# A change to a kernel

A Trainium2 kernel in raw Bass. Each change is traced through the code before it is run; then its result is given, and at the end why.

## The inputs

From the reference program:

~~~python
D_MODEL = 1024
BATCH = 1
SEQ = 2048
DEPTH = 1
DEC_BATCH = 1
DEC_SEQ = 64
PAST_LEN = 128
CHUNK = 64
EPS = 1e-6
NEG_INF = -1e30
MLA_HEADS = 8
MLA_NOPE = 64
MLA_ROPE = 32
MLA_V = 64
Q_LORA = 256
KV_LORA = 128
ROPE_BASE = 10000.0
MLA_SCALE = 1.0 / math.sqrt(MLA_NOPE + MLA_ROPE)
Q_BLOCK = 128
SWA_HEADS = 8
SWA_KV_HEADS = 2
SWA_GROUP = SWA_HEADS // SWA_KV_HEADS
SWA_HEAD_DIM = 64
WINDOW = 128
WIN_CHUNKS = WINDOW // CHUNK
SWA_SCALE = 1.0 / math.sqrt(SWA_HEAD_DIM)
N_BUCKETS = 32
MAX_DISTANCE = 128
D_FF = 2816
CONV_W = 3
MLA_WIDTH = MLA_HEADS * MLA_V
SWA_WIDTH = SWA_HEADS * SWA_HEAD_DIM
SWA_KV_WIDTH = SWA_KV_HEADS * SWA_HEAD_DIM
D_MIX = MLA_WIDTH + SWA_WIDTH
D_IN = Q_LORA + KV_LORA + MLA_ROPE + SWA_WIDTH + 2 * SWA_KV_WIDTH
IN_SPLIT_POINTS = (Q_LORA, Q_LORA + KV_LORA, Q_LORA + KV_LORA + MLA_ROPE,
                   Q_LORA + KV_LORA + MLA_ROPE + SWA_WIDTH,
                   Q_LORA + KV_LORA + MLA_ROPE + SWA_WIDTH + SWA_KV_WIDTH)
def setup_inputs(seed: int = 0) -> dict:
    key = jax.random.key(seed)
    ks = jax.random.split(key, 32)
    f32 = jnp.float32
    def nrm(k, shape, scale):
        return jax.random.normal(k, shape, f32) * scale
    def gain(k, n):
        return 1.0 + 0.05 * jax.random.normal(k, (DEPTH, n), f32)
    return {
        "x_prompt": nrm(ks[0], (BATCH, SEQ, D_MODEL), 1.0),
        "x_sample": nrm(ks[1], (DEC_BATCH, DEC_SEQ, D_MODEL), 1.0),
        "cache_mla_ckv": nrm(ks[2], (DEPTH, DEC_BATCH, PAST_LEN, KV_LORA), 1.0),
        "cache_mla_kpe": nrm(ks[3], (DEPTH, DEC_BATCH, PAST_LEN, MLA_ROPE), 1.0),
        "cache_swa_k": nrm(ks[4], (DEPTH, DEC_BATCH, WINDOW, SWA_KV_HEADS, SWA_HEAD_DIM), 1.0),
        "cache_swa_v": nrm(ks[5], (DEPTH, DEC_BATCH, WINDOW, SWA_KV_HEADS, SWA_HEAD_DIM), 1.0),
        "state_ffn_conv": nrm(ks[6], (DEPTH, DEC_BATCH, CONV_W - 1, 2 * D_FF), 1.0),
        "rel_bias": nrm(ks[7], (N_BUCKETS, SWA_HEADS), 0.2),
        "g_attn_pre": gain(ks[8], D_MODEL),
        "g_attn_post": gain(ks[9], D_MODEL),
        "g_ffn_pre": gain(ks[10], D_MODEL),
        "g_ffn_post": gain(ks[11], D_MODEL),
        "w_in": nrm(ks[12], (DEPTH, D_MODEL, D_IN), D_MODEL ** -0.5),
        "g_q": gain(ks[13], Q_LORA),
        "w_uq": nrm(ks[14], (DEPTH, Q_LORA, MLA_HEADS * (MLA_NOPE + MLA_ROPE)), Q_LORA ** -0.5),
        "g_kv": gain(ks[15], KV_LORA),
        "w_ukv": nrm(ks[16], (DEPTH, KV_LORA, MLA_HEADS * (MLA_NOPE + MLA_V)), KV_LORA ** -0.5),
        "swa_sinks": nrm(ks[17], (DEPTH, SWA_HEADS), 0.5),
        "w_out": nrm(ks[18], (DEPTH, D_MIX, D_MODEL), D_MIX ** -0.5),
        "w_up": nrm(ks[19], (DEPTH, D_MODEL, 2 * D_FF), D_MODEL ** -0.5),
        "conv_w": nrm(ks[20], (DEPTH, CONV_W, 2 * D_FF), CONV_W ** -0.5),
        "conv_b": nrm(ks[21], (DEPTH, 2 * D_FF), 0.01),
        "w_down": nrm(ks[22], (DEPTH, D_FF, D_MODEL), D_FF ** -0.5),
    }
def setup_inputs(seed=0):
    import zlib
    import numpy as np
    out = dict(_drawn_inputs(seed))
    spreads = {}
    factors = {'swa_sinks': 8.0, 'conv_b': 6.622}
    for name, (base, spread) in spreads.items():
        noise = np.random.default_rng([zlib.crc32(name.encode()), seed]).standard_normal(out[name].shape)
        drawn = base * np.exp(spread * noise) if base else spread * noise
        out[name] = __import__('jax').numpy.asarray(drawn.astype(out[name].dtype))
    for name, factor in factors.items():
        out[name] = (out[name] * factor).astype(out[name].dtype)
    return out
~~~

## The kernel

This version passes the check below. Parts that the changes do not touch are left out, as marked.

~~~python
from contextlib import ExitStack
import concourse.bass as bass
from concourse import mybir
ALU = mybir.AluOpType
ACT = mybir.ActivationFunctionType
F32 = mybir.dt.float32
F32R = mybir.dt.float32r
AX_X = mybir.AxisListType.X
P = 128
D_MODEL = 1024
SEQ = 2048
DEC = 64
PAST = 128
# ... lines 14 to 17 left out
NOPE = 64
ROPE = 32
V_DIM = 64
# ... lines 21 to 23 left out
MLA_SCALE = 1.0 / (NOPE + ROPE) ** 0.5
# ... lines 25 to 33 left out
KD = D_MODEL // P
KF = D_FF // P
BLOCKS = 5
TB = 424
TL = TOK - (BLOCKS - 1) * TB
TLP = TL - DEC
HALF = KF // 2
IN_TILES = 10
N_REL = WINDOW + 2 * CHUNK - 1
def project_inputs(nc, d):
    with ExitStack() as ctx:
        def sb(name, shape, dt=F32):
            return ctx.enter_context(nc.sbuf_tensor(name, shape, dt))
        def sem(name):
            return ctx.enter_context(nc.semaphore(name))
        SLOTS = 4
        RAWS = 2
        RING = 4
        NX = 24
        w_raw = sb("pi_w_raw", [P, RAWS, KD, P])
        w_hi = sb("pi_w_hi", [P, SLOTS, KD, P], F32R)
        w_lo = sb("pi_w_lo", [P, SLOTS, KD, P], F32R)
        x_raw = sb("pi_x_raw", [P, KD, TB])
        x_hi = sb("pi_x_hi", [P, 2, KD, TB], F32R)
        x_lo = sb("pi_x_lo", [P, 2, KD, TB], F32R)
        sq = sb("pi_sq", [P, 2, TB])
        zeros = sb("pi_zeros", [P, WINDOW])
        ones = sb("pi_ones", [P, P])
        ss = sb("pi_ss", [P, TB])
        rms = sb("pi_rms", [P, 2, TB])
# ... lines 64 to 70 left out
        gx = sb("pi_gx", [P, KD])
        eps_col = sb("pi_eps", [P, 1])
# ... lines 73 to 77 left out
        old_raw = sb("pi_old_raw", [P, PAST])
        old_hi = sb("pi_old_hi", [P, PAST], F32R)
        old_lo = sb("pi_old_lo", [P, PAST], F32R)
        turn = sb("pi_turn", [P, 2, TB])
        turned = sb("pi_turned", [P, 2, TB])
        ring = sb("pi_ring", [P, RING, 2, 512], F32R)
        acc = ctx.enter_context(nc.psum_tensor("pi_acc", [P, 2, 512], F32))
        st = ctx.enter_context(nc.psum_tensor("pi_st", [P, 2, 512], F32))
# ... lines 86 to 93 stand in the diff
        wx_hi_made = sem("pi_wx_hi_made")
        wx_split = sem("pi_wx_split")
        w_hi_made = sem("pi_w_hi_made")
        w_split = sem("pi_w_split")
        chunk_done = sem("pi_chunk_done")
        acc_free = sem("pi_acc_free")
        x_hi_made = sem("pi_x_hi_made")
        x_split = sem("pi_x_split")
        sq_made = sem("pi_sq_made")
        sq_added = sem("pi_sq_added")
        summed = [sem("pi_summed0"), sem("pi_summed1"), sem("pi_summed2")]
        rms_made = [sem("pi_rms0"), sem("pi_rms1"), sem("pi_rms2")]
# ... lines 106 to 125 left out
        block = ctx.enter_context(nc.Block())
        TILES = IN_TILES * BLOCKS
        def cols(b):
            return TB * b, TB if b < BLOCKS - 1 else TL
        PER = [("nope", i) for i in range(4)] + [("rope", g) for g in range(2)] + \
# ... lines 131 to 137 stand in the diff
            if b > 0:
                for e in after[j]:
                    one(b - 1, e)
        def last_expansions(one):
            for e in range(len(PER)):
                one(BLOCKS - 1, e)
            for e in range(len(OLD)):
                one(BLOCKS, e)
        def item(b, e):
            return PER[e] if b < BLOCKS else OLD[e]
# ... lines 148 to 151 left out
            return 10 * b + e + 1
        def width(b, e):
            kind, _ = item(b, e)
            if kind in ("value", "old value"):
                return (cols(b)[1] // 4 if kind == "value" else PAST), 512
# ... lines 157 to 169 stand in the diff
                if b >= 2:
                    sp.wait_ge(ex_free, bank(b - 2, 6))
                for g in range(4):
                    sp.dma_start(rope[32 * g:32 * g + 32, b % 2, :, 0:n],
                                 d["rope_rows"][:, :, col:col + n]).then_inc(rope_in[b % 2], 16)
            def head_cols(lo, hi):
                return d["w_head"][:, :, lo:hi].rearrange("h p c -> p h c")
            for t in range(RAWS, SLOTS + 1):
                load_w(t)
            sp.wait_ge(made, 2)
            sp.dma_start(d["k_scr"][:, 0:WINDOW], zeros[:, 0:WINDOW]).then_inc(tail_out, 16)
            load_rope(0)
            sp.dma_start(old_raw[:], d["cache_ckv"]).then_inc(old_in, 16)
            def wx(lo, hi):
# ... lines 184 to 196 stand in the diff
                kind, i = item(b, e)
                _, slot, _ = place(b, e)
                rows, n = width(b, e)
                if kind == "rope":
# ... lines 201 to 203 left out
                c0 = cols(b)[0] if b < BLOCKS else TOK
# ... lines 205 to 215 left out
            for b in range(BLOCKS):
                col, n = cols(b)
                last = b == BLOCKS - 1
                for j in range(IN_TILES):
                    g = j % 2
                    t = IN_TILES * b + j
# ... lines 222 to 237 stand in the diff
                        sp.wait_ge(staged, 6 * b + j - 3)
                    if 4 <= j < 8:
                        sp.dma_start(d["q_scr"][j - 4][:, col:col + n], stage[:, g, 0:n]).then_inc(stored[g], 16)
                    if j == 8:
# ... lines 242 to 244 left out
                    if last and j >= 8:
# ... lines 246 to 249 left out
                    if j == 5 and b >= 1 and not last:
                        load_rope(b + 1)
            last_expansions(keep)
            sp.wait_ge(kpe_stored, 16 * BLOCKS)
            sp.wait_ge(ckv_stored, 16 * BLOCKS)
            for g in range(2):
                sp.wait_ge(stored[g], 16 * 3 * BLOCKS)
            total = len(PER) * BLOCKS + len(OLD)
            for s in range(RING):
                sp.wait_ge(ring_out[s], 16 * len(range(s, total, RING)))
# ... lines 260 to 271 stand in the diff
                    act.wait_ge(rstd_made[1], b + 1)
                act.activation(rms[:, min(kind, 1), 0:n], st[:, min(kind, 1), 0:n], ACT.Sqrt, bias=eps_col[:, 0:1],
# ... lines 274 to 283 stand in the diff
                _, slot, uses = place(b, e)
                rows, n = width(b, e)
                if kind in ("value", "old value"):
                    return
                if uses:
                    act.wait_ge(ring_out[slot], 16 * uses)
                if kind == "rope":
                    act.wait_ge(turn_done, 2 * b + i + 1)
                    src = turned[:, i, 0:n]
                else:
# ... lines 294 to 311 stand in the diff
                for j in range(IN_TILES):
                    t = IN_TILES * b + j
                    if t + SLOTS - 1 < TILES and t > 0:
                        w_hi_of(t + SLOTS - 1)
                    if j == 0 and b > 0:
                        root(0, b, n, D_MODEL)
                    if 1 <= j <= KD and not last:
                        x_tile(b + 1, j - 1, 1 - par)
                    if j == 2:
# ... lines 321 to 333 stand in the diff
                            act.wait_ge(lat_done, 3 * b + m + 1)
                            act.activation(lat_hi[:, m, 0:n], lat[:, m, 0:n], ACT.Copy).then_inc(lat_hi_made, 1)
                    expansions(b, j, split_high)
            last_expansions(split_high)
        @block.gpsimd
        def _(pool):
# ... lines 340 to 360 stand in the diff
                dve.wait_ge(x_hi_made, 8 * b + k + 1)
                dve.scalar_tensor_tensor(out=x_lo[:, par, k], in0=x_raw[:, k, 0:TB], scalar=gx[:, k:k + 1],
                                         in1=x_hi[:, par, k].bitcast(F32), op0=ALU.mult,
                                         op1=ALU.subtract).then_inc(x_split, 1)
            def invert(kind, b, n):
                dve.wait_ge(rms_made[kind], b + 1)
                dve.reciprocal(rstd[:, min(kind, 1), 0:n], rms[:, min(kind, 1), 0:n]).then_inc(rstd_made[kind], 1)
                dve.wait_ge(rstd_made[kind], b + 1)
            def rope_low(b, i):
# ... lines 370 to 372 left out
                dve.tensor_tensor(ring[:, slot, 1, 0:w], turned[:, i, 0:w], ring[:, slot, 0, 0:w].bitcast(F32),
                                  ALU.subtract).then_inc(turn_lo, 1)
            def split_low(b, e):
# ... lines 376 to 385 left out
                if kind == "rope":
# ... lines 387 to 391 left out
                    for part in range(2):
                        dve.wait_ge(ex_done, first + part + 1)
                        dve.tensor_tensor(turn[:, part, 0:n], ex[:, (first + part) % 4, 0:n],
                                          rope[:, b % 2, part, 0:n], ALU.mult).then_inc(ex_free, 1)
# ... lines 396 to 401 left out
                dve.wait_ge(ring_hi, highs(b, e))
                dve.tensor_tensor(ring[0:rows, slot, 1, 0:n], ex[0:rows, bank(b, e) % 4, 0:n],
                                  ring[0:rows, slot, 0, 0:n].bitcast(F32), ALU.subtract).then_inc(ex_free, 1)
            def split_low_in_turn(b, e):
# ... lines 406 to 424 stand in the diff
                def product_times_rstd(j, out, sem_, rows=slice(0, P)):
                    dve.wait_ge(chunk_done, IN_TILES * b + j + 1)
                    dve.tensor_tensor(out, acc[rows, j % 2, 0:n], rstd[rows, 0, 0:n], ALU.mult).then_inc(sem_, 1)
                for j in range(IN_TILES):
                    g = j % 2
                    t = IN_TILES * b + j
                    if t + SLOTS - 1 < TILES and t > 0:
                        w_lo_of(t + SLOTS - 1)
                    if j == 0 and b > 0:
                        invert(0, b, n)
                    if j < 2:
                        product_times_rstd(j, lat[:, j, 0:n], acc_free)
                    if 1 <= j <= KD and not last:
                        x_tile(b + 1, j - 1, 1 - par)
# ... lines 439 to 442 left out
                    if j == 3:
                        if b:
                            dve.wait_ge(kpe_stored, 16 * b)
                        product_times_rstd(3, kp[64:P, 0, 0:n], kp_made, slice(64, P))
# ... lines 447 to 455 left out
                                          ALU.add).then_inc(kpe_made, 1)
                    if j >= 4:
                        if 3 * b + (j - 4) // 2:
                            dve.wait_ge(stored[g], 16 * (3 * b + (j - 4) // 2))
# ... lines 460 to 476 stand in the diff
                                              ALU.subtract).then_inc(lat_split, 1)
                    expansions(b, j, split_low_in_turn)
            last_expansions(split_low_in_turn)
        @block.tensor
        def _(pe):
            pe.wait_ge(made, 3)
            def total(kind, parts, n):
                for m, part in enumerate(parts):
                    mm = pe.matmul(st[:, min(kind, 1), 0:n], ones[:], part, start=(m == 0), stop=(m == len(parts) - 1))
                mm.then_inc(summed[kind], 1)
            def three(out, lhs_hi, lhs_lo, rhs_hi, rhs_lo, first=True, last=True):
                pe.matmul(out, lhs_hi, rhs_hi, start=first, stop=False)
                pe.matmul(out, lhs_hi, rhs_lo, start=False, stop=False)
                return pe.matmul(out, lhs_lo, rhs_hi, start=False, stop=last)
            def from_queries(out, at, step, n):
                for m in range(2):
                    mm = three(out, wx_hi[:, at + step * m], wx_lo[:, at + step * m], lat_hi[:, m, 0:n],
                               lat_lo[:, m, 0:n], m == 0, m == 1)
                return mm
            def expand(b, e):
                kind, i = item(b, e)
                rows, n = width(b, e)
                if e == 0:
                    if b == 0:
                        pe.wait_ge(wx_split, 4)
                    if b < BLOCKS:
                        pe.wait_ge(lat_split, 3 * b + 3)
                at = bank(b, e)
                for part in range(2 if kind == "rope" else 1):
                    if at + part >= 4:
                        pe.wait_ge(ex_free, at + part - 3)
                    out = ex[0:rows, (at + part) % 4, 0:n]
                    if kind == "nope":
                        mm = from_queries(out, i, 4, n)
                    elif kind == "rope":
                        mm = from_queries(out, 8 + 4 * part + i, 2, n)
                    elif kind == "key":
                        mm = three(out, wx_hi[:, 16 + i], wx_lo[:, 16 + i], lat_hi[:, 2, 0:n], lat_lo[:, 2, 0:n])
                    elif kind == "old key":
                        mm = three(out, wx_hi[:, 16 + i], wx_lo[:, 16 + i], old_hi[:], old_lo[:])
                    else:
                        vw_hi = wx_hi[:, 20:24].rearrange("p a c -> p (a c)")
                        vw_lo = wx_lo[:, 20:24].rearrange("p a c -> p (a c)")
                        if kind == "value":
                            c = slice(i * rows, (i + 1) * rows)
                            mm = three(out, lat_hi[:, 2, c], lat_lo[:, 2, c], vw_hi, vw_lo)
                        else:
                            mm = three(out, old_hi[:], old_lo[:], vw_hi, vw_lo)
                    mm.then_inc(ex_done, 1)
            for b in range(BLOCKS):
                n, par = cols(b)[1], b % 2
# ... lines 528 to 554 stand in the diff
                    expansions(b, j, expand)
            last_expansions(expand)
def window_attention(nc, d, ahead):
    with ExitStack() as ctx:
        def sb(name, shape, dt=F32):
            return ctx.enter_context(nc.sbuf_tensor(name, shape, dt))
        def sem(name):
            return ctx.enter_context(nc.semaphore(name))
# ... lines 563 to 587 left out
        sc = ctx.enter_context(nc.psum_tensor("wa_sc", [P, 4, 2, W2], F32))
        tr = ctx.enter_context(nc.psum_tensor("wa_tr", [P, 2, 4, P], F32))
        ov = ctx.enter_context(nc.psum_tensor("wa_ov", [P, HEADS, SWA_DIM], F32))
        tt = ctx.enter_context(nc.psum_tensor("wa_tt", [P, 4, P], F32))
        const_in = sem("wa_const_in")
# ... lines 593 to 651 left out
        def _(sp):
            sp.dma_start(ident[:], d["identity"]).then_inc(const_in, 16)
            sp.dma_start(onehot[:], d["onehot"]).then_inc(const_in, 16)
            sp.dma_start(rel[:], d["rel_bias"]).then_inc(const_in, 16)
            sp.dma_start(sink[:], d["sinks"]).then_inc(const_in, 16)
# ... lines 657 to 687 left out
            def store(t, p, n):
                sp.wait_ge(out_copied, t + 3)
                cols = bass.ds(t * P, P) if n == P else slice(SEQ, TOK)
# ... lines 691 to 704 left out
        def _(pool):
# ... lines 706 to 709 left out
            for g in range(2):
                pool.memset(ahead["v"][:, g, :, V_DIM * (1 - g):V_DIM * (2 - g)], 1.0).then_inc(rows_set, 1)
# ... lines 712 to 716 left out
        def _(pe):
            pe.wait_ge(const_in, 64)
# ... lines 719 to 725 left out
            def front(t, p, n):
                keys = W2 if n == P else WINDOW + DEC
                pe.wait_ge(qkv_in[p], 48 * nth(t, p) if n == P else 48 * (NT // 2) + 64)
                for q in range(4):
                    pe.wait_ge(biased, 4 * t + q + 1)
                    for e in range(2):
                        h = 2 * q + e
                        rows = slice(0, 64) if h < SWA_GROUP else slice(64, P)
                        mm = pe.matmul(sc[0:n, q, e, 0:keys], q_t[rows, p, h % 4, 0:n], k_t[rows, p, 0:keys],
                                       start=True, stop=True)
                    mm.then_inc(sc_done, 1)
# ... lines 737 to 745 left out
            def back(t, p, n):
                keys = (P, P if n == P else DEC)
                for g in range(4):
                    pe.wait_ge(exp_done, 8 * t + 2 * g + 2)
                    pe.wait_ge(tr_copied, 4 * t + g + 1)
                    for m in range(4):
                        half = m % 2
                        mm = pe.transpose(tr[0:keys[half], g % 2, m, 0:n],
                                          prob[0:n, p, 2 * g + m // 2, half * P:half * P + keys[half]],
                                          ident[0:n, 0:n])
                    mm.then_inc(tr_done, 1)
# ... lines 757 to 761 left out
            def values(t, p, n, keys, g):
# ... lines 763 to 768 left out
                for m in range(4):
                    h, half = 2 * g + m // 2, m % 2
                    kv = h // SWA_GROUP * SWA_DIM
                    src = ((v[:, 1 - p], v[:, p]) if n == P else (v_cache, v_new))[half]
                    mm = pe.matmul(ov[0:n, h], probT[0:keys[half], g, m, 0:n],
                                   src[0:keys[half], kv:kv + SWA_DIM], start=(half == 0), stop=(half == 1))
                if g == 3:
                    mm.then_inc(ov_done, 1)
            def tail(t, p, n):
# ... lines 778 to 780 left out
                for m in range(4):
                    mm = pe.transpose(tt[:, m, 0:n], out[0:n, p, 2 * m:2 * m + 2].rearrange("p a b -> p (a b)"),
                                      ident[0:n, 0:n])
                mm.then_inc(out_turned, 1)
            walk(pe, front, back, tail)
        @block.scalar
        def _(act):
# ... lines 788 to 799 left out
            def keep_v(t, p, n):
                act.wait_ge(v_turned, t + 1)
                act.activation((v[:, p] if n == P else v_new)[0:n], tt[0:n, 0, :], ACT.Copy).then_inc(v_copied, 1)
            def back(t, p, n):
                for g in range(4):
                    act.wait_ge(tr_done, 4 * t + g + 1)
                    act.activation(probT[:, g], tr[:, g % 2], ACT.Copy).then_inc(tr_copied, 1)
                if n == P:
                    keep_v(t + 1, 1 - p, P if not (isinstance(t, int) and t == NT - 1) else DEC)
            def tail(t, p, n):
                act.wait_ge(out_turned, t + 1)
                act.wait_ge(att_out[p], 16 * nth(t, p))
                act.activation(outT[:, p, :, 0:n], tt[:, :, 0:n], ACT.Copy).then_inc(out_copied, 1)
            def late():
                act.wait_ge(ahead["in"], 32)
                for g in range(2):
                    act.activation(ahead["k"][64:96, g, 0], ahead["kpe"][64:96], ACT.Copy).then_inc(high_made, 1)
            walk(act, front, back, tail, back_first=True, late=late)
        @block.vector
        def _(dve):
            dve.sem_inc(biased, 4)
            dve.sem_inc(normed, 1)
            dve.wait_ge(const_in, 64)
# ... lines 823 to 860 left out
            def late():
                for g in range(2):
                    dve.wait_ge(high_made, g + 1)
                    dve.tensor_tensor(ahead["k"][64:96, g, 1], ahead["kpe"][64:96],
                                      ahead["k"][64:96, g, 0].bitcast(F32), ALU.subtract)
            walk(dve, front, back, tail, late=late)
def latent_attention(nc, d, ahead):
    with ExitStack() as ctx:
        def sb(name, shape, dt=F32):
            return ctx.enter_context(nc.sbuf_tensor(name, shape, dt))
        def sem(name):
            return ctx.enter_context(nc.semaphore(name))
        def psum(name, shape):
            return ctx.enter_context(nc.psum_tensor(name, shape, F32))
        UQ = 512
        QT = UQ // P
        KR = NOPE + ROPE + 1
# ... lines 878 to 885 left out
        part = sb("la_part", [P, 2, QT, 6])
# ... lines 887 to 924 left out
        first_tile = [tiles.index((pos, 0)) for pos in range(len(ORDER))]
        last_tile = [first_tile[pos] + len(key_tiles(u)) - 1 for pos, u in enumerate(ORDER)]
        first_chunk = [chunks.index((pos, 0)) for pos in range(len(ORDER))]
# ... lines 928 to 952 left out
        def out_rows(p):
            return slice(p * V_DIM, (p + 1) * V_DIM)
# ... lines 955 to 957 left out
        def walk(eng, prologue, step, tail):
            prologue()
            def pair(i, last):
                for p in range(2):
                    for s in range(NKT):
                        step(i, p, s, not (last and p == 1))
# ... lines 964 to 1003 left out
        def _(pool):
            for g in range(2):
                pool.memset(part[:, g], LOW).then_inc(prep, 1)
# ... lines 1007 to 1017 left out
        def _(pe):
# ... lines 1019 to 1028 left out
            def max_row(i, p, pos):
# ... lines 1030 to 1032 left out
                for t in range(QT if ORDER[pos] < 4 else 1):
                    mm = pe.transpose(mt[0:1, t * P:(t + 1) * P], top[:, (5 * p + pos) % 2, t:t + 1], ident[:])
                mm.then_inc(mt_done, 1)
            def score_tile(i, p, s):
# ... lines 1037 to 1044 left out
                for term, (a, b) in enumerate(((0, 0), (0, 1), (1, 0))):
                    mm = pe.matmul(out, k[0:KR, p, a, c0:c0 + keys], q[0:KR, p, b, n0 + off:n0 + n],
                                   start=(term == 0), stop=(term == 2))
                mm.then_inc(sc_done, 1)
            def value_tile(i, p, s):
# ... lines 1050 to 1055 left out
                if diag:
                    pe.wait_ge(masked, 2 * len(diagonal) * i + len(diagonal) * p + diagonal.index(s) + 1)
# ... lines 1058 to 1085 left out
        def _(act):
            def row(i, p, pos):
# ... lines 1088 to 1090 left out
                act.activation(q[96:97, p, 0, n0:n0 + n], mt[0:1, 0:n], ACT.Copy, scale=-1.0).then_inc(row_set, 1)
            def exp_tile(i, p, s):
# ... lines 1093 to 1098 left out
                act.activation(prob[0:keys, (NKT * p + s) % RING, off:n], sc[0:keys, s % 3, off:n], ACT.Exp,
                               scale=MLA_SCALE).then_inc(exp_done, 1)
            def keep_output(i, p, pos):
# ... lines 1102 to 1104 left out
                act.activation(raw[:, pos, 0:n], ov[:, (5 * p + pos) % 2, 0:n], ACT.Copy).then_inc(ov_kept, 1)
# ... lines 1106 to 1125 left out
        def _(dve):
            dve.wait_ge(prep, 3)
            def maximum(i, p, pos, m):
# ... lines 1129 to 1134 left out
                op = dve.tensor_reduce(part[0:rows, par, t, slot:slot + 1], sx[0:rows, bank, 0:seen], AX_X, ALU.max)
                if diag:
                    op = dve.tensor_reduce(part[64:P, par, t, 0:1], sx[64:P, bank, seen:n], AX_X, ALU.max)
                op.then_inc(sx_free, 1)
            def maxima(i, p, pos):
# ... lines 1140 to 1142 left out
                dve.tensor_reduce(top[0:rows, par, 0:count], part[0:rows, par, 0:count, 0:slots], AX_X,
                                  ALU.max).then_inc(top_done, 1)
            def invert(i, p, pos, t, n_parts):
                y, n = unit_no(i, p, pos), cols(ORDER[pos])[1]
                if t == 0:
                    ge(dve, normed, y)
                    dve.wait_ge(ov_kept, y + 1)
                span = slice(t * P, min(n, (t + 1) * P))
                op = dve.reciprocal(rec[out_rows(p), span], raw[out_rows(1 - p), pos, span])
                if t == n_parts - 1:
                    op.then_inc(rec_done, 1)
# ... lines 1154 to 1168 left out
            def step(i, p, s, more):
                for pos, m in plan(s, more):
                    maxima_after(*(following(i, p) if pos in OF_NEXT else (i, p)), pos, m)
                for i_, p_, pos, t, n in norms(i, p, s):
                    invert(i_, p_, pos, t, n)
# ... lines 1174 to 1180 left out
def mix_and_ffn(nc, d):
    with ExitStack() as ctx:
        def sb(name, shape, dt=F32):
            return ctx.enter_context(nc.sbuf_tensor(name, shape, dt))
        def sem(name):
            return ctx.enter_context(nc.semaphore(name))
        w_raw = sb("mf_w_raw", [P, 2, HALF, P])
        w_hi = sb("mf_w_hi", [P, 2, HALF, P], F32R)
        w_lo = sb("mf_w_lo", [P, 2, HALF, P], F32R)
# ... lines 1190 to 1203 left out
        sq = sb("mf_sq", [P, 2, TB])
        ss = sb("mf_ss", [P, 2, TB])
        rms = sb("mf_rms", [P, TB])
        rstd = sb("mf_rstd", [P, 2, TB])
        zeros = sb("mf_zeros", [P, TB])
        ones = sb("mf_ones", [P, P])
# ... lines 1210 to 1212 left out
        eps_col = sb("mf_eps", [P, 1])
        acc = ctx.enter_context(nc.psum_tensor("mf_acc", [P, 2, 512], F32))
        st = ctx.enter_context(nc.psum_tensor("mf_st", [P, 512], F32))
        const_in = sem("mf_const_in")
        prep = sem("mf_prep")
        w_in = [sem("mf_w_in0"), sem("mf_w_in1")]
        att_in = sem("mf_att_in")
        att_first = [sem(f"mf_att_first{k}") for k in range(KD // 2)]
        x_in = sem("mf_x_in")
        w_hi_made = sem("mf_w_hi_made")
        w_split = sem("mf_w_split")
        chunk_done = sem("mf_chunk_done")
# ... lines 1225 to 1227 left out
        sq_made = sem("mf_sq_made")
        sq_added = sem("mf_sq_added")
        summed = sem("mf_summed")
        rms_made = sem("mf_rms_made")
# ... lines 1232 to 1271 left out
        def walk(eng, do):
# ... lines 1273 to 1326 left out
            def down_projection(B):
# ... lines 1328 to 1330 left out
                for i in range(KD // 2):
                    for e in range(4):
                        dd, half = e // 2, e % 2
# ... lines 1334 to 1384 left out
        def _(sp):
            def begin():
                sp.dma_start(w_raw[:, 0, 0:KD], d["w_out"][0]).then_inc(w_in[0], 16)
                for k in range(0, KD, 2):
                    sp.dma_start(y[:, k:k + 2, 0:TB], d["att"][:, k:k + 2, 0:TB]).then_inc(att_first[k // 2], 16)
                sp.dma_start(w_raw[:, 1, 0:KD], d["w_out"][1]).then_inc(w_in[1], 16)
                sp.dma_start(eps_col[:], d["eps"]).then_inc(const_in, 16)
                sp.dma_start(gains[:], d["gains"]).then_inc(const_in, 16)
                sp.dma_start(conv_w[:], d["conv_w"]).then_inc(const_in, 16)
                sp.dma_start(conv_b[:], d["conv_b"]).then_inc(const_in, 16)
                sp.dma_start(halo_s[:], d["conv_state"]).then_inc(const_in, 16)
                sp.dma_start(x1[:, 0:KD], d["x"][:, :, 0:TB]).then_inc(x_in, 16)
            def load_att(col, n):
                sp.dma_start(y[:, :, 0:n], d["att"][:, :, bass.ds(col, n)]).then_inc(att_in, 16)
            def look(cp, g, kind, idx):
                sp.wait_ge(w_split, cp + g + 1)
                if kind == "out":
                    sp.dma_start(w_raw[:, g, 0:KD], d["w_out"][bass.ds(2 * idx + g, 1)]
                                 .rearrange("o p k m -> p (o k) m")).then_inc(w_in[g], 16)
                elif kind == "up":
                    sp.dma_start(w_raw[:, g, 0:KD], d["w_up"][bass.ds(2 * idx + g, 1)]
                                 .rearrange("o p k m -> p (o k) m")).then_inc(w_in[g], 16)
                else:
                    sp.dma_start(w_raw[:, g], d["w_down"][2 * idx + g]).then_inc(w_in[g], 16)
# ... lines 1409 to 1411 left out
            def load_next(B, prev):
# ... lines 1413 to 1417 left out
                sp.dma_start(x1[:, bass.ds(B.next.par * KD, KD), 0:B.next.n],
                             d["x"][:, :, bass.ds(B.next.col, B.next.n)]).then_inc(x_in, 16)
            def end(B):
# ... lines 1421 to 1423 left out
                sp.wait_ge(y_made, KD * BLOCKS)
                sp.dma_start(d["y"][:, :, B.col:B.col + B.n], y[:, :, 0:B.n]).then_inc(y_out, 16)
                sp.wait_ge(y_out, 16 * BLOCKS)
# ... lines 1427 to 1429 left out
        def _(pool):
            def begin():
                pool.memset(zeros[:], 0.0).then_inc(prep, 1)
                pool.memset(ones[:], 1.0).then_inc(prep, 1)
                pool.memset(halo[:], 0.0).then_inc(prep, 1)
                pool.wait_ge(prep, 3)
                pool.sem_inc(sq_added, 2)
            def add_square(kind, slot, sqi, n, first, norm):
                if first and not (isinstance(norm, int) and norm == 0):
                    pool.wait_ge(summed, norm)
# ... lines 1440 to 1457 left out
        def _(pe):
            def begin():
                pe.wait_ge(prep, 3)
            def chunk(g, c, t, rhs_hi, rhs_lo, n, count, first, last, wait_k=None):
# ... lines 1462 to 1464 left out
                for k in range(count):
                    if wait_k:
                        wait_k(k)
                    for m, (w, x) in enumerate(((w_hi, rhs_hi), (w_hi, rhs_lo), (w_lo, rhs_hi))):
                        mm = pe.matmul(acc[:, t_bank[0], 0:n], w[:, g, k], x[:, k, 0:n],
# ... lines 1470 to 1482 left out
            def down_mm(B, i, dd, half, c, t):
# ... lines 1484 to 1486 left out
                part = slice(half * HALF, (half + 1) * HALF)
# ... lines 1488 to 1495 left out
        def _(act):
            def w_hi_of(g, load, count):
                act.wait_ge(w_in[g], 16 * load)
                act.activation(w_hi[:, g, 0:count], w_raw[:, g, 0:count], ACT.Copy).then_inc(w_hi_made, 1)
# ... lines 1500 to 1526 left out
            def invert(kind, idx, n):
                act.wait_ge(summed, idx + 1)
                act.activation(rms[:, 0:n], st[:, 0:n], ACT.Sqrt, bias=eps_col[:, 0:1],
                               scale=1.0 / D_MODEL).then_inc(rms_made, 1)
# ... lines 1531 to 1571 left out
        def _(dve):
            def w_lo_of(c, g, count):
                dve.wait_ge(w_hi_made, c + 1)
                dve.tensor_tensor(w_lo[:, g, 0:count], w_raw[:, g, 0:count], w_hi[:, g, 0:count].bitcast(F32),
                                  ALU.subtract).then_inc(w_split, 1)
# ... lines 1577 to 1590 left out
            def invert(kind, idx, n):
                dve.wait_ge(rms_made, idx + 1)
                dve.reciprocal(rstd[:, kind, 0:n], rms[:, 0:n]).then_inc(rstd_made, 1)
                dve.wait_ge(rstd_made, idx + 1)
# ... lines 1595 to 1653 left out
def load_head(sp, d, ahead, i, g):
# ... lines 1655 to 1657 left out
    half = slice(V_DIM * g, V_DIM * (g + 1))
# ... lines 1659 to 1662 left out
    for part in range(2):
# ... lines 1664 to 1667 left out
def encoder_layer(nc, d):
# ... lines 1669 to 1673 left out
    with ExitStack() as ctx:
        ahead = {"in": ctx.enter_context(nc.semaphore("ahead_in")),
                 "head_in": [ctx.enter_context(nc.semaphore(f"ahead_head_in{g}")) for g in range(2)]}
# ... lines 1677 to 1682 left out
def constants():
    import numpy as np
    half = ROPE // 2
# ... lines 1686 to 1738 left out
        "w_in": w_in_tiles,
# ... lines 1740 to 1794 left out
~~~

## The check

Each version is built for the chip and then run in the instruction-level simulator with its race detector on. The run must end, and the outputs must be finite and agree with the reference within bounds. A version can fail by a data race, a semaphore race, a deadlock, NaN or inf, wrong values, a read of memory that it has not written, or a refusal by the build. The simulator fills memory that was never written with NaN and refuses most reads of bytes that still belong to an earlier tile.

## Change 1, to the kernel above

~~~diff
--- before.py
+++ after.py
@@ -86,8 +86,14 @@
         ex = ctx.enter_context(nc.psum_tensor("pi_ex", [P, 4, 512], F32))
         const_in = sem("pi_const_in")
         made = sem("pi_made")
+        table_in = sem("pi_table_in")
         w_in = [sem(f"pi_w_in{s}") for s in range(RAWS)]
         x_in = sem("pi_x_in")
+        x_first = [sem(f"pi_x_first{k}") for k in range(KD // 2)]
+        gx_in = sem("pi_gx_in")
+        w_first = [sem("pi_w_first0"), sem("pi_w_first1")]
+        first_sq = sem("pi_first_sq")
+        first_summed = sem("pi_first_summed")
         rope_in = [sem("pi_rope_in0"), sem("pi_rope_in1")]
         wx_in = sem("pi_wx_in")
         old_in = sem("pi_old_in")
@@ -131,7 +137,7 @@
               [("key", i) for i in range(4)] + [("value", c) for c in range(4)]
         OLD = [("old key", i) for i in range(4)] + [("old value", 0)]
         BANKS = 16
-        after = [[0], [1, 2], [3], [4, 5], [6], [7, 8], [9], [10, 11], [12, 13], []]
+        after = [[0, 1], [2, 3], [4], [5, 6], [7], [8, 9], [10, 11], [12, 13], [], []]
         def bank(b, e):
             return BANKS * b + e + max(0, min(e - 4, 2))
         def expansions(b, j, one):
@@ -157,13 +163,17 @@
             return P, (cols(b)[1] if b < BLOCKS else PAST)
         @block.sync
         def _(sp):
-            sp.dma_start(gx[:], d["g_attn_pre"]).then_inc(const_in, 16)
+            sp.dma_start(w_raw[:, 0, 0:KD // 2], d["w_in"][0][:, 0:KD // 2]).then_inc(w_first[0], 16)
+            sp.dma_start(x_raw[:, 0:2, 0:TB], d["x"][:, 0:2, 0:TB]).then_inc(x_first[0], 16)
+            sp.dma_start(gx[:], d["g_attn_pre"]).then_inc(gx_in, 16)
+            sp.dma_start(x_raw[:, 2:4, 0:TB], d["x"][:, 2:4, 0:TB]).then_inc(x_first[1], 16)
+            sp.dma_start(w_raw[:, 0, KD // 2:KD], d["w_in"][0][:, KD // 2:KD]).then_inc(w_first[1], 16)
+            for k in range(4, KD, 2):
+                sp.dma_start(x_raw[:, k:k + 2, 0:TB], d["x"][:, k:k + 2, 0:TB]).then_inc(x_first[k // 2], 16)
+            sp.dma_start(w_raw[:, 1], d["w_in"][1]).then_inc(w_in[1], 16)
             sp.dma_start(glat[:], d["g_lat"]).then_inc(const_in, 16)
-            sp.dma_start(x_raw[:, :, 0:TB], d["x"][:, :, 0:TB]).then_inc(x_in, 16)
-            for t in range(RAWS):
-                sp.dma_start(w_raw[:, t], d["w_in"][t]).then_inc(w_in[t], 16)
             def load_w(t):
-                sp.wait_ge(w_split, t - RAWS + 1)
+                sp.wait_ge(w_split, t - RAWS + 2)
                 sp.dma_start(w_raw[:, t % RAWS], d["w_in"][t % IN_TILES]).then_inc(w_in[t % RAWS], 16)
             def load_rope(b):
                 col, n = cols(b)
@@ -184,13 +194,14 @@
                 return wx_raw[:, lo:hi].rearrange("p a (h c) -> p (a h) c", h=2 if hi - lo == 4 else 4)
             for m in range(2):
                 sp.dma_start(wx(4 * m, 4 * m + 4), head_cols(m * P, m * P + NOPE)).then_inc(wx_in, 16)
-            sp.wait_ge(wx_split, 1)
-            for m in range(2):
-                sp.dma_start(wx(2 * m, 2 * m + 2), head_cols(m * P + NOPE, m * P + NOPE + ROPE)).then_inc(wx_in, 16)
-                sp.dma_start(wx(4 + 2 * m, 6 + 2 * m), head_cols(m * P + NOPE + ROPE, m * P + P)).then_inc(wx_in, 16)
-            sp.wait_ge(wx_split, 2)
-            sp.dma_start(wx(0, 4), head_cols(2 * P, 2 * P + NOPE)).then_inc(wx_in, 16)
-            sp.dma_start(wx(4, 8), head_cols(2 * P + NOPE, 2 * P + NOPE + V_DIM)).then_inc(wx_in, 16)
+            def more_wx(part):
+                sp.wait_ge(wx_split, part)
+                for m in range(2 if part == 1 else 0):
+                    sp.dma_start(wx(2 * m, 2 * m + 2), head_cols(m * P + NOPE, m * P + NOPE + ROPE)).then_inc(wx_in, 16)
+                    sp.dma_start(wx(4 + 2 * m, 6 + 2 * m), head_cols(m * P + NOPE + ROPE, m * P + P)).then_inc(wx_in, 16)
+                if part == 2:
+                    sp.dma_start(wx(0, 4), head_cols(2 * P, 2 * P + NOPE)).then_inc(wx_in, 16)
+                    sp.dma_start(wx(4, 8), head_cols(2 * P + NOPE, 2 * P + NOPE + V_DIM)).then_inc(wx_in, 16)
             sp.dma_start(d["swa_k_s"][:, 0:WINDOW - DEC], d["cache_k"][:, DEC:WINDOW]).then_inc(tail_out, 16)
             sp.dma_start(d["swa_v_s"][:, 0:WINDOW - DEC], d["cache_vT"][:, DEC:WINDOW]).then_inc(tail_out, 16)
             def keep(b, e):
@@ -222,16 +233,20 @@
                     if t + 5 < TILES:
                         load_w(t + 5)
                     if j == 0 and not last:
-                        sp.wait_ge(sq_made, 8 * b + 8)
+                        if b:
+                            sp.wait_ge(sq_made, 8 * b)
+                        else:
+                            sp.wait_ge(first_sq, KD)
                         sp.wait_ge(x_split, 8 * b + 8)
                         sp.dma_start(x_raw[:, :, 0:TB], d["x"][:, :, col + TB:col + 2 * TB]).then_inc(x_in, 16)
-                    if j == 1 and not last:
-                        if b == 0:
-                            load_rope(1)
+                    if b == 0 and j == 1:
+                        load_rope(1)
+                    if b == 0 and j in (4, 6):
+                        more_wx(j // 2 - 1)
                     if j == 4:
                         sp.wait_ge(kpe_made, b + 1)
                         sp.dma_start(d["kpe"][:, col:col + n], kp[64:96, 0, 0:n]).then_inc(kpe_stored, 16)
-                    if j == 6:
+                    if j == 8:
                         sp.wait_ge(lat_done, 3 * b + 3)
                         sp.dma_start(d["ckv"][:, col:col + n], lat[:, 2, 0:n]).then_inc(ckv_stored, 16)
                     if j >= 4:
@@ -260,12 +275,25 @@
             sp.wait_ge(tail_out, 16 * 7)
         @block.scalar
         def _(act):
-            act.wait_ge(const_in, 32)
+            act.wait_ge(made, 3)
+            act.activation(rms[:, 0, 0:1], eps_col[:, 0:1], ACT.Copy).then_inc(table_in, 1)
             def w_hi_of(t):
-                act.wait_ge(w_in[t % RAWS], 16 * (t // RAWS + 1))
+                act.wait_ge(w_in[t % RAWS], 16 * (t // RAWS + t % 2))
                 if t >= SLOTS:
                     act.wait_ge(chunk_done, t - SLOTS + 1)
                 act.activation(w_hi[:, t % SLOTS], w_raw[:, t % RAWS], ACT.Copy).then_inc(w_hi_made, 1)
+            def first_w_hi(half):
+                part = slice(half * KD // 2, (half + 1) * KD // 2)
+                act.wait_ge(w_first[half], 16)
+                act.activation(w_hi[:, 0, part], w_raw[:, 0, part], ACT.Copy).then_inc(w_hi_made, 1)
+            def first_x_tile(k):
+                if k == 0:
+                    act.wait_ge(gx_in, 16)
+                act.wait_ge(x_first[k // 2], 16)
+                act.activation(x_hi[:, 0, k], x_raw[:, k, 0:TB], ACT.Copy, scale=gx[:, k:k + 1]).then_inc(x_hi_made, 1)
+                if k >= 2:
+                    act.wait_ge(first_summed, k - 1)
+                act.activation(sq[:, k % 2, 0:TB], x_raw[:, k, 0:TB], ACT.Square).then_inc(first_sq, 1)
             def root(kind, b, n, width):
                 act.wait_ge(summed[kind], b + 1)
                 if kind == 2:
@@ -274,10 +302,10 @@
                                scale=1.0 / width).then_inc(rms_made[kind], 1)
             def x_tile(b, k, par):
                 if k == 0:
-                    act.wait_ge(x_in, 16 * b + 16)
+                    act.wait_ge(x_in, 16 * b)
                 act.activation(x_hi[:, par, k], x_raw[:, k, 0:TB], ACT.Copy, scale=gx[:, k:k + 1]).then_inc(x_hi_made, 1)
-                if k >= 2 or b:
-                    act.wait_ge(sq_added, 7 * b + (max(1, k - 2) if k >= 2 else k - 1))
+                if b > 1 or k >= 2:
+                    act.wait_ge(sq_added, 7 * (b - 1) + (max(1, k - 2) if k >= 2 else k - 1))
                 act.activation(sq[:, k % 2, 0:TB], x_raw[:, k, 0:TB], ACT.Square).then_inc(sq_made, 1)
             def split_high(b, e):
                 kind, i = item(b, e)
@@ -294,18 +322,22 @@
                     act.wait_ge(ex_done, bank(b, e) + 1)
                     src = ex[0:rows, bank(b, e) % 4, 0:n]
                 act.activation(ring[0:rows, slot, 0, 0:n], src, ACT.Copy).then_inc(ring_hi, 1)
-            for t in range(SLOTS - 1):
-                w_hi_of(t)
+            first_w_hi(0)
             for k in range(KD):
-                x_tile(0, k, 0)
-            for s in range(3):
+                first_x_tile(k)
+                if k == 1:
+                    first_w_hi(1)
+                if k == 4:
+                    w_hi_of(1)
+            root(0, 0, TB, D_MODEL)
+            w_hi_of(2)
+            w_hi_of(3)
+            def wx_hi_of(s):
                 act.wait_ge(wx_in, (32, 96, 128)[s])
                 act.activation(wx_hi[:, 8 * s:8 * s + 8], wx_raw[:], ACT.Copy).then_inc(wx_hi_made, 1)
-                if s == 0:
-                    w_hi_of(SLOTS - 1)
-                    root(0, 0, TB, D_MODEL)
-            act.wait_ge(old_in, 16)
-            act.activation(old_hi[:], old_raw[:], ACT.Copy).then_inc(wx_hi_made, 1)
+                if s == 2:
+                    act.wait_ge(old_in, 16)
+                    act.activation(old_hi[:], old_raw[:], ACT.Copy).then_inc(wx_hi_made, 1)
             for b in range(BLOCKS):
                 col, n = cols(b)
                 last, par = b == BLOCKS - 1, b % 2
@@ -321,13 +353,15 @@
                         for m in range(2):
                             act.wait_ge(acc_free, 10 * b + m + 1)
                             act.activation(lat_sq[:, m, 0:n], lat[:, m, 0:n], ACT.Square).then_inc(lat_sq_made, 1)
-                    if j == 4:
+                    if b == 0 and j in (3, 5, 8):
+                        wx_hi_of((3, 5, 8).index(j))
+                    if j == 5:
                         root(1, b, n, Q_LORA)
                         act.wait_ge(acc_free, 10 * b + 3)
                         act.activation(lat_sq[:, 0, 0:n], lat[:, 2, 0:n], ACT.Square).then_inc(lat_sq_made, 1)
-                    if j == 5:
+                    if j == 7:
                         root(2, b, n, KV_LORA)
-                    if j == 9:
+                    if j == 8:
                         if b:
                             act.wait_ge(ex_done, BANKS * b)
                         for m in range(3):
@@ -340,21 +374,25 @@
             pool.memset(zeros[:], 0.0).then_inc(made, 1)
             pool.memset(ones[:], 1.0).then_inc(made, 1)
             pool.memset(eps_col[:], EPS).then_inc(made, 1)
-            for b in range(BLOCKS):
+            for b in range(1, BLOCKS):
                 n = cols(b)[1]
-                if b:
+                if b > 1:
                     pool.wait_ge(summed[0], b)
                 for k in range(1, KD):
-                    pool.wait_ge(sq_made, 8 * b + k + 1)
+                    pool.wait_ge(sq_made, 8 * (b - 1) + k + 1)
                     if k > 1:
-                        pool.wait_ge(sq_added, 7 * b + k - 1)
+                        pool.wait_ge(sq_added, 7 * (b - 1) + k - 1)
                     pool.tensor_tensor(ss[:, 0:n], sq[:, k % 2, 0:n], sq[:, 0, 0:n] if k == 1 else ss[:, 0:n],
                                        ALU.add).then_inc(sq_added, 1)
         @block.vector
         def _(dve):
-            dve.wait_ge(const_in, 32)
+            def first_w_lo(half):
+                part = slice(half * KD // 2, (half + 1) * KD // 2)
+                dve.wait_ge(w_hi_made, half + 1)
+                dve.tensor_tensor(w_lo[:, 0, part], w_raw[:, 0, part], w_hi[:, 0, part].bitcast(F32),
+                                  ALU.subtract).then_inc(w_split, 1)
             def w_lo_of(t):
-                dve.wait_ge(w_hi_made, t + 1)
+                dve.wait_ge(w_hi_made, t + 2)
                 dve.tensor_tensor(w_lo[:, t % SLOTS], w_raw[:, t % RAWS], w_hi[:, t % SLOTS].bitcast(F32),
                                   ALU.subtract).then_inc(w_split, 1)
             def x_tile(b, k, par):
@@ -406,19 +444,24 @@
                 if b < BLOCKS and e == 6:
                     rope_low(b, 1)
                 split_low(b, e)
-            for t in range(SLOTS - 1):
-                w_lo_of(t)
+            first_w_lo(0)
+            dve.wait_ge(gx_in, 16)
             for k in range(KD):
                 x_tile(0, k, 0)
-            for s in range(3):
+                if k == 1:
+                    first_w_lo(1)
+                if k == 4:
+                    w_lo_of(1)
+            invert(0, 0, TB)
+            w_lo_of(2)
+            w_lo_of(3)
+            def wx_lo_of(s):
                 dve.wait_ge(wx_hi_made, s + 1)
                 dve.tensor_tensor(wx_lo[:, 8 * s:8 * s + 8], wx_raw[:], wx_hi[:, 8 * s:8 * s + 8].bitcast(F32),
                                   ALU.subtract).then_inc(wx_split, 1)
-                if s == 0:
-                    w_lo_of(SLOTS - 1)
-                    invert(0, 0, TB)
-            dve.wait_ge(wx_hi_made, 4)
-            dve.tensor_tensor(old_lo[:], old_raw[:], old_hi[:].bitcast(F32), ALU.subtract).then_inc(wx_split, 1)
+                if s == 2:
+                    dve.wait_ge(wx_hi_made, 4)
+                    dve.tensor_tensor(old_lo[:], old_raw[:], old_hi[:].bitcast(F32), ALU.subtract).then_inc(wx_split, 1)
             for b in range(BLOCKS):
                 col, n = cols(b)
                 last, par = b == BLOCKS - 1, b % 2
@@ -460,17 +503,21 @@
                         product_times_rstd(j, stage[:, g, 0:n], staged)
                         dve.wait_ge(staged, 6 * b + j - 3)
                         dve.sem_inc(acc_free, 1)
-                    if j == 4:
+                    if b == 0 and j in (3, 5, 8):
+                        wx_lo_of((3, 5, 8).index(j))
+                    if j == 5:
+                        if b == 0:
+                            dve.wait_ge(const_in, 16)
                         invert(1, b, n)
                         for m in range(2):
                             dve.scalar_tensor_tensor(out=lat[:, m, 0:n], in0=lat[:, m, 0:n], scalar=glat[:, m:m + 1],
                                                      in1=rstd[:, 1, 0:n], op0=ALU.mult,
                                                      op1=ALU.mult).then_inc(lat_done, 1)
-                    if j == 5:
+                    if j == 7:
                         invert(2, b, n)
                         dve.scalar_tensor_tensor(out=lat[:, 2, 0:n], in0=lat[:, 2, 0:n], scalar=glat[:, 2:3],
                                                  in1=rstd[:, 1, 0:n], op0=ALU.mult, op1=ALU.mult).then_inc(lat_done, 1)
-                    if j == 9:
+                    if j == 8:
                         for m in range(3):
                             dve.wait_ge(lat_hi_made, 3 * b + m + 1)
                             dve.tensor_tensor(lat_lo[:, m, 0:n], lat[:, m, 0:n], lat_hi[:, m, 0:n].bitcast(F32),
@@ -528,27 +575,34 @@
                 for j in range(IN_TILES):
                     t = IN_TILES * b + j
                     g, s = j % 2, t % SLOTS
-                    pe.wait_ge(w_split, t + 1)
+                    if t:
+                        pe.wait_ge(w_split, t + 2)
                     if t >= 2:
                         pe.wait_ge(acc_free, t - 1)
                     for k in range(KD):
+                        if t == 0 and k % (KD // 2) == 0:
+                            pe.wait_ge(w_split, k // (KD // 2) + 1)
                         if j == 0:
                             pe.wait_ge(x_split, 8 * b + k + 1)
                         for m, (w, x) in enumerate(((w_hi, x_hi), (w_hi, x_lo), (w_lo, x_hi))):
                             mm = pe.matmul(acc[:, g, 0:n], w[:, s, k], x[:, par, k, 0:n],
                                            start=(k == 0 and m == 0), stop=(k == KD - 1 and m == 2))
-                    mm.then_inc(chunk_done, 1)
-                    if j == 0:
-                        pe.wait_ge(sq_added, 7 * b + 7)
-                        if b:
-                            pe.wait_ge(rms_made[0], b)
+                        if k == KD - 1:
+                            mm.then_inc(chunk_done, 1)
+                        if t == 0:
+                            pe.wait_ge(first_sq, k + 1)
+                            mm = pe.matmul(st[:, 0, 0:n], ones[:], sq[:, k % 2, 0:n], start=(k == 0), stop=(k == KD - 1))
+                            mm.then_inc(first_summed if k < KD - 1 else summed[0], 1)
+                    if j == 0 and b:
+                        pe.wait_ge(sq_added, 7 * b)
+                        pe.wait_ge(rms_made[0], b)
                         total(0, [ss[:, 0:n]], n)
-                    if j == 3:
+                    if j == 4:
                         pe.wait_ge(lat_sq_made, 3 * b + 2)
                         if b:
                             pe.wait_ge(rms_made[2], b)
                         total(1, [lat_sq[:, 0, 0:n], lat_sq[:, 1, 0:n]], n)
-                    if j == 5:
+                    if j == 6:
                         pe.wait_ge(lat_sq_made, 3 * b + 3)
                         pe.wait_ge(rms_made[1], b + 1)
                         total(2, [lat_sq[:, 0, 0:n]], n)
~~~

### Trace

1. The hunks, in order.
   - Semaphores: adds `table_in`, `x_first[0..3]`, `gx_in`, `w_first[0..1]`, `first_sq`, `first_summed`.
   - `after`: block b-1's expansions are packed into j=0..7.
   - Sync start: tile 0 of `w_raw` and block 0 of `x_raw` arrive in pieces; `load_w` waits on `w_split` one higher.
   - `more_wx`: the later `wx_raw` loads move into block 0 at j=4 and j=6.
   - Sync loop: the x reload waits on `first_sq` at b=0; the ckv store moves to j=8.
   - Scalar start: a warming write of `rms[:,0,0:1]`, `first_w_hi`, `first_x_tile`, and new `w_in` counts.
   - Scalar x_tile: `x_in` and `sq_added` are renumbered by one block.
   - Scalar loop: `wx_hi_of` at j=3, 5, 8; roots at j=5 and 7; `lat_hi` at j=8.
   - Gpsimd: block 0 is dropped and counts shift.
   - Vector: mirrors the Scalar order; `glat` is waited for at j=5.
   - Tensor: block 0's square sum becomes eight matmuls into `st[:,0]` inside chunk 0; totals 1 and 2 move to j=4 and j=6.

2. Weight counts. `first_w_hi` raises `w_hi_made` to 1 and 2, and tile t≥1 makes it t+2. `w_lo_of` waits on `t + 2`, and `w_split` follows the same numbering. `load_w(2)` waits on `w_split` 2 (both halves of tile 0), `load_w(3)` on 3 (tile 1), and `load_w(4)` on 4 (tile 2). Each overwritten slot has therefore been split.
   For `w_in`, the count is `16 * (t // RAWS + t % 2)`. t=1 gives 16, its initial DMA. t=2 gives 16, the first increment on `w_in[0]` now that tile 0 uses `w_first`. t=3 gives 32, t=4 gives 32, and t=49 gives 16*25=400, which is 25 odd tiles. All match the issued DMAs.

3. Can the start deadlock? Sync stops at `load_w(4)`, which needs tile 2 split after `root(0, 0, TB, D_MODEL)`. That root needs `summed[0]`, hence all eight k of chunk 0. These need tile 0, x block 0 and gx, all queued earlier. Tensor at k=4 needs `w_split` 2; `first_w_lo(1)` follows k=1 on Vector, and `first_w_hi(1)` follows k=1 on Scalar. Scalar at k=2 waits on `first_summed` 1, given by square matmul 0, which needs only k=0 data. At k=7 it waits on 6, given by matmul 5. `w_hi_of(1)` after k=4 needs only the initial `w_raw[:, 1]` DMA. The start proceeds.

4. The `sq` slots. `first_x_tile(k)` rewrites slot k%2 once matmul k-2 has raised `first_summed` to k-1, so that reuse is ordered. The suspicion is block 1, k=0 and 1, where the new `if b > 1 or k >= 2` skips any wait. Their old readers are square matmuls 6 and 7. Scalar has already passed `act.wait_ge(summed[kind], b + 1)` in `root(0, 0, ...)`, and matmul 7 raises `summed[0]`. The Trainium skill's TensorE page states that MATMULs start and complete in program order, so matmul 6 is done too.
   In block 1, k=2 waits on `sq_added` 1, the add that reads k=0 and k=1. Block 2 at k=0 waits on 6 (the add of k=6), and k=1 on 7. Gpsimd's wait `8 * (b - 1) + k + 1` fits `sq_made` beginning at block 1. `ss` is rewritten in block 2 after `summed[0]` reaches 2, which is Tensor's total for block 1.

5. Two accumulation groups interleave in chunk 0: `acc[:, 0]` and `st[:, 0]`. Each [P, 2, 512] fp32 tensor gives one 2 KiB bank per index. The Trainium skill's PSUM page says that a first matmul clears bits only in its own bank, so `start=(k == 0)` on `st` does not disturb `acc`. Scalar reads `st` only after `summed[0]`. `ones` was written by Gpsimd before `pe.wait_ge(made, 3)`. The square sum adds the same eight terms as before.

6. x loads. `x_first[k // 2]` covers k pairs 0 to 3, each with one DMA. Vector reads `x_raw` after `x_hi_made`, which follows that wait, and reads `gx` after `gx_in`. The block 1 reload waits on `first_sq` 8 and `x_split` 8, covering both engines' reads. At b=1 it waits on `sq_made` 8, block 1's last square. `x_in` at block 1 is awaited at 16, its first DMA, and block 4 at 64.

7. The warming write touches `rms[:, 0, 0:1]` and reads `eps_col` after `made` 3. Does the later root collide with it? The root waits on `summed[0]`, which depends on `first_sq` from later Scalar instructions, and that queue is strict FIFO by the skill. It is ordered, and the root overwrites the value before `invert` reads it. Nothing waits on `table_in`, which is harmless.

8. `wx_raw`. The first two DMAs give 32 for `wx_hi_of(0)` at j=3. `more_wx(1)` at Sync j=4 waits on `wx_split` 1 and adds four DMAs, giving 96 for `wx_hi_of(1)` at j=5. `more_wx(2)` at j=6 waits on 2 and gives 128 for j=8. Could Sync fail to reach j=4? Its `load_w(9)` needs `w_split` 9, tile 7, split at the top of Vector j=4. `more_wx` comes before the `kpe_made` wait and needs only Vector j=3. At j=6, `load_w(11)` needs tile 9, split at the top of Vector j=6, before Vector's j=6 `stored[0]` wait for 16. That wait needs Sync's j=4 store, already issued. At j=8 `old` brings `wx_split` to 4, which Tensor awaits in block 1. No cycle shows.

9. Latent path. Total 1 follows chunk 4 and root 1 is at j=5. Scalar then rewrites `lat_sq[:, 0]`, after `summed[1]` has shown total 1 read it. Total 2 after chunk 6 waits on `lat_sq_made` 3b+3 and on `rms_made[1]`; root 2 at j=7 waits on `rstd_made[1]`. Vector scales `lat[:, 2]` only after `rms_made[2]`, hence after the square was taken. `lat_hi` at j=8 waits on all three `lat_done`, and the ckv store at Sync j=8 waits on 3b+3. The reuse wait before the next write of `lat[:, 2]` lies in omitted lines. `glat` is now the only printed DMA on `const_in`, and Vector waits on 16 before its first use.

10. Expansions. At j=8 Scalar waits on `ex_done` 16*b before replacing `lat_hi`. Block b-1's last item, e=13, now ends at Tensor j=7, so this is satisfiable; leaving it at j=8 would have locked, but `[12, 13]` sits at j=7. `lat_lo` is protected through `lat_hi_made`. With four ring slots and at most two items per j, an item's slot predecessor e-4 is stored at an earlier j. For e=6 at j=3, Tensor position 8 needs `ex_free` 5, given by e=4's first part at j=2. `load_rope(b + 1)` at j=5 waits for `bank(b - 1, 6)`, met by e=5 at j=3. Item 0 of block 1 waits on `lat_split` 3, set at j=8 of block 0.

11. Weighing: no printed line yields a race, cycle or misnumbered count. The riskiest new access is Scalar's unwaited rewrite of `sq` in block 1, closed by `act.wait_ge(summed[kind], b + 1)` in the preceding root. The next is the `lat_hi` rewrite at j=8, closed by `act.wait_ge(ex_done, BANKS * b)`. Residual doubt lies in the omitted lines. The forecast is a pass.

Verdict before the run: it passes the check (chance of passing: 88 in 100).

### Result

The version passed the check. It also gave the right result on a Trainium2 chip.

## Why change 1 passed

A near version failed with a semaphore race:

~~~text
SemaphoreRace: Activation (I-457) waits for semaphore $100 pi_const_in >= 16, which can be met by SP (I-54) (incremented it to 16) and also by SP (I-60) (incremented it to 32): on hardware the wait may pass after either.
~~~

From that version to this one (the hunks that bear on the fault; 3 others are left out):

~~~diff
--- before.py
+++ after.py
@@ -91,4 +91,5 @@
         x_in = sem("pi_x_in")
         x_first = [sem(f"pi_x_first{k}") for k in range(KD // 2)]
+        gx_in = sem("pi_gx_in")
         w_first = [sem("pi_w_first0"), sem("pi_w_first1")]
         first_sq = sem("pi_first_sq")
@@ -165,5 +166,5 @@
             sp.dma_start(w_raw[:, 0, 0:KD // 2], d["w_in"][0][:, 0:KD // 2]).then_inc(w_first[0], 16)
             sp.dma_start(x_raw[:, 0:2, 0:TB], d["x"][:, 0:2, 0:TB]).then_inc(x_first[0], 16)
-            sp.dma_start(gx[:], d["g_attn_pre"]).then_inc(const_in, 16)
+            sp.dma_start(gx[:], d["g_attn_pre"]).then_inc(gx_in, 16)
             sp.dma_start(x_raw[:, 2:4, 0:TB], d["x"][:, 2:4, 0:TB]).then_inc(x_first[1], 16)
             sp.dma_start(w_raw[:, 0, KD // 2:KD], d["w_in"][0][:, KD // 2:KD]).then_inc(w_first[1], 16)
@@ -288,5 +289,5 @@
             def first_x_tile(k):
                 if k == 0:
-                    act.wait_ge(const_in, 16)
+                    act.wait_ge(gx_in, 16)
                 act.wait_ge(x_first[k // 2], 16)
                 act.activation(x_hi[:, 0, k], x_raw[:, k, 0:TB], ACT.Copy, scale=gx[:, k:k + 1]).then_inc(x_hi_made, 1)
@@ -447,5 +446,5 @@
                 split_low(b, e)
             first_w_lo(0)
-            dve.wait_ge(const_in, 16)
+            dve.wait_ge(gx_in, 16)
             for k in range(KD):
                 x_tile(0, k, 0)
@@ -509,5 +508,5 @@
                     if j == 5:
                         if b == 0:
-                            dve.wait_ge(const_in, 32)
+                            dve.wait_ge(const_in, 16)
                         invert(1, b, n)
                         for m in range(2):
~~~

The place most easily broken is the first wait for `gx`. In the near version the `gx` load incremented `const_in`, as the later `glat` load did, and Scalar waited with `act.wait_ge(const_in, 16)`. The message names SP I-54, which incremented `pi_const_in` to 16, and SP I-60, which incremented it to 32: likely the `gx` and `glat` loads, which stand six DMA starts apart in the printed order. Activation I-457 is likely the wait in `first_x_tile`.

The deciding rule comes from the message: a wait must not be one that either of two increments can meet, when the one it does not count is ordered neither after the wait nor after the increments it counts. The Trainium skill's DMA page gives the reason: completion is not FIFO per issuing engine, and two DMAs in flight on one semaphore can fill a count together before the first has landed.

Here `gx` has its own semaphore. `.then_inc(gx_in, 16)` is its only printed increment, and Scalar and Vector both wait with `wait_ge(gx_in, 16)`. Of the printed lines, only `glat` is left on `const_in`, so `dve.wait_ge(const_in, 16)` at j=5 means that load alone. The kernel before the change shared `const_in` too, but both engines waited there for 32, the full total of both loads.

The trace in hindsight. The forecast was right. Steps 6 and 9 hold the deciding facts: `gx` is read after `gx_in`, and `glat` is the only printed DMA on `const_in`. The trace did not say that a shared count of 16 was the risk.

Step 10 is false twice. "leaving it at j=8 would have locked": items 12 and 13 take relative positions 14 and 15, which need positions 10 and 11 freed. Those are items 8 and 9, placed at j=6 or earlier in the old table, so Tensor could finish without the Vector's j=8. "Item 0 of block 1 waits on `lat_split` 3": it is block 0's item, issued during loop block 1; block 1's own item waits for 6.

Step 10's ring-slot claim rests on the left-out `place`. The pass settles the omitted `lat` reuse wait for the check.

To carry over. When a change moves a DMA's first use earlier, check whether another DMA in flight increments the same semaphore. A wait below the full total of both needs a semaphore of its own, unless the increment it does not count is ordered after the wait or after the increments it counts.
